# A change to a kernel

A Trainium2 kernel in raw Bass. Each change is traced through the code before it is run; then its result is given, and at the end why.

## The inputs

From the reference program:

~~~python
D_MODEL = 1024
BATCH = 1
SEQ = 2048
DEPTH = 1
HEAD_DIM = 64
A_HEADS = 8
B_HEADS = 8
B_KV_HEADS = 2
IDX_HEADS = 4
IDX_DIM = 64
TOPK_MAX = 256
WINDOW = 128
BLOCK = 128
N_BUCKETS = 32
MAX_DISTANCE = 128
D_FF = 3072
CONV_W = 3
LN_EPS = 1e-5
ALPHA = (2 * DEPTH) ** 0.25
BETA = (8 * DEPTH) ** -0.25
A_Q = A_HEADS * HEAD_DIM
A_KV = HEAD_DIM
IDX_Q = IDX_HEADS * IDX_DIM
IDX_K = IDX_DIM
IDX_W = IDX_HEADS
B_Q = B_HEADS * HEAD_DIM
B_KV = B_KV_HEADS * HEAD_DIM
GATE = 2 * D_MODEL
IN_SIZES = (A_Q, A_KV, A_KV, IDX_Q, IDX_K, IDX_W, B_Q, B_KV, B_KV, GATE)
IN_VALUE_SLOTS = (2, 8)
D_IN = sum(IN_SIZES)
SPLIT_POINTS = tuple(int(c) for c in np.cumsum(IN_SIZES)[:-1])
kernel_name = "hybrid_dsa_swa_sink_gated_deepnorm"
_drawn_inputs = setup_inputs
def setup_inputs(seed: int = 0) -> dict:
    key = jax.random.key(seed)
    ks = jax.random.split(key, 16)
    f32 = jnp.float32
    nrm = lambda k, shape, s: jax.random.normal(k, shape, f32) * s
    col_scale = jnp.concatenate([
        jnp.full((n,), BETA if idx in IN_VALUE_SLOTS else 1.0, f32)
        for idx, n in enumerate(IN_SIZES)])
    return {
        "x": nrm(ks[0], (BATCH, SEQ, D_MODEL), 1.0),
        "w_in": nrm(ks[1], (DEPTH, D_MODEL, D_IN), D_MODEL ** -0.5) * col_scale,
        "w_pa": nrm(ks[2], (DEPTH, A_Q, D_MODEL), A_Q ** -0.5 * BETA),
        "w_pb": nrm(ks[3], (DEPTH, B_Q, D_MODEL), B_Q ** -0.5 * BETA),
        "w_o": nrm(ks[4], (DEPTH, D_MODEL, D_MODEL), D_MODEL ** -0.5 * BETA),
        "attn_sinks": nrm(ks[5], (DEPTH, B_HEADS), 0.5),
        "rel_bias": nrm(ks[6], (N_BUCKETS, A_HEADS + B_HEADS), 0.5),
        "ln1_g": 1.0 + nrm(ks[7], (DEPTH, D_MODEL), 0.02),
        "ln1_b": nrm(ks[8], (DEPTH, D_MODEL), 0.02),
        "w_up": nrm(ks[9], (DEPTH, D_MODEL, 2 * D_FF), D_MODEL ** -0.5 * BETA),
        "conv_w": nrm(ks[10], (DEPTH, CONV_W, 2 * D_FF), CONV_W ** -0.5),
        "conv_b": nrm(ks[11], (DEPTH, 2 * D_FF), 0.02),
        "w_down": nrm(ks[12], (DEPTH, D_FF, D_MODEL), D_FF ** -0.5 * BETA),
        "ln2_g": 1.0 + nrm(ks[13], (DEPTH, D_MODEL), 0.02),
        "ln2_b": nrm(ks[14], (DEPTH, D_MODEL), 0.02),
    }
def setup_inputs(seed=0):
    import zlib
    import numpy as np
    out = dict(_drawn_inputs(seed))
    spreads = {}
    factors = {'w_pa': 4.281,
     'w_pb': 3.557,
     'w_o': 2.741,
     'attn_sinks': 29.528,
     'rel_bias': 7.048,
     'ln1_g': 7.754,
     'ln1_b': 8.184,
     'conv_b': 8.0,
     'ln2_g': 7.512,
     'ln2_b': 7.876}
    for name, (base, spread) in spreads.items():
        noise = np.random.default_rng([zlib.crc32(name.encode()), seed]).standard_normal(out[name].shape)
        drawn = base * np.exp(spread * noise) if base else spread * noise
        out[name] = __import__('jax').numpy.asarray(drawn.astype(out[name].dtype))
    for name, factor in factors.items():
        out[name] = (out[name] * factor).astype(out[name].dtype)
    return out
~~~

## The kernel

This version passes the check below. Parts that the changes do not touch are left out, as marked.

~~~python
from contextlib import ExitStack
import concourse.bass as bass
from concourse import mybir
ALU = mybir.AluOpType
ACT = mybir.ActivationFunctionType
AX = mybir.AxisListType
F32 = mybir.dt.float32
F32R = mybir.dt.float32r
BF16 = mybir.dt.bfloat16
I32 = mybir.dt.int32
P = 128
SEQ, DM, DH = 2048, 1024, 64
NB = SEQ // P
KT = DM // P
HEADS = 8
QW = HEADS * P
# ... lines 17 to 24 left out
D_IN = C_G + 2 * DM
NEG = -1.0e30
LOW = -3.0e38
CH = 512
NCH = SEQ // CH
BAND = 384
class Stage:
# ... lines 32 to 36 left out
    def __exit__(self, *a):
        done = self.ctx.__exit__(*a)
# ... lines 39 to 41 left out
    def sb(self, name, shape, dt):
        return self.ctx.enter_context(self.nc.sbuf_tensor(f"{self.name}_{name}", shape, dt))
    def ps(self, name, shape, dt=F32):
        return self.ctx.enter_context(self.nc.psum_tensor(f"{self.name}_{name}", shape, dt))
    def sem(self, name):
        self.sems.append(self.nc.alloc_semaphore(f"{self.name}_{name}"))
# ... lines 48 to 56 left out
def stage_front(nc, xt, w_idx, w_main, rel, onehot, zt, mask, bands, ident, sca, khh, near, nearq, kva):
    with Stage(nc, "frt") as s:
# ... lines 59 to 61 left out
        M, NA = len(blocks), 5
# ... lines 63 to 69 left out
        def first(name, shape, dt):
            return early.enter_context(nc.sbuf_tensor(f"frt_{name}", shape, dt))
# ... lines 72 to 100 left out
        junk = s.sb("junk", [P, 2, SEQ], BF16)
# ... lines 102 to 106 left out
        S = {n: s.sem(n) for n in names}
# ... lines 108 to 123 left out
        plan = [("x", 0, 0), ("iw", 0, 0), ("x", 0, 1), ("iw", 1, 0), ("x", 1, 0), ("x", 1, 1)]
# ... lines 125 to 188 left out
        def _(sp):
# ... lines 190 to 257 left out
        def _(pool):
# ... lines 259 to 287 left out
        def _(act):
            counts = 0
            for op, j, k in plan:
                if op == "x":
                    a, kk = j % 2, slice(4 * k, 4 * k + 4)
                    act.wait_ge(lx[a][k], 16 * (j // 2 + 1))
                    act.activation(xh[:, a, kk, :], xr[:, a, kk, :], ACT.Copy).then_inc(S["xhd" if j < 4 else "xhp"], 1)
                elif op == "iw":
                    act.wait_ge(S[f"iw{j}"], 16)
                    act.activation(ih[:, 4 * j:4 * j + 4, :], ir[:, 4 * j:4 * j + 4, :], ACT.Copy).then_inc(S["iwh"], 1)
                elif op == "w":
                    act.wait_ge(S[f"lw{j % RW}"], 16 * (j // RW + 1))
                    act.activation(wh[:, j % RW], wr[:, j % RW], ACT.Copy).then_inc(S["whd"], 1)
                elif op == "move":
                    t, cs = k, slice(j * CH, (j + 1) * CH)
                    act.wait_ge(S["cm"], 3 * j + t + 1)
                    if t < 2:
# ... lines 305 to 308 left out
                        act.activation(qst[DH:P, j % 2, 2 * t + 1, :], acc[DH:P, t, :], ACT.Copy).then_inc(S["iev"], 1)
                    else:
# ... lines 311 to 314 left out
                        act.activation(khh[DH:P, cs], acc[0:DH, t, :], ACT.Copy).then_inc(S["iev"], 1)
                elif op == "score":
                    n, c, w = work[j]
                    for h in range(IDX_HEADS):
                        act.wait_ge(S["dm"], IDX_HEADS * j + h + 1)
                        if j:
                            act.wait_ge(S["dd"], IDX_HEADS * (j - 1) + h + 1)
                        act.activation(rl[:, h, 0:w], dots[:, h, 0:w], ACT.Relu).then_inc(S["rd"], 1)
                elif op == "evict":
# ... lines 324 to 326 left out
                    act.activation(out[:, j % RO, :], acc[:, j % 4, :], ACT.Copy).then_inc(S["ev"], 1)
# ... lines 328 to 336 left out
        def _(dve):
# ... lines 338 to 357 left out
            def accumulate(g):
# ... lines 359 to 365 left out
                dve.tensor_scalar(o, rl[:, 0, 0:w], wi[:, n, 0:1], None, ALU.mult).then_inc(S["dd"], 1)
                for h in range(1, IDX_HEADS):
                    dve.wait_ge(S["rd"], IDX_HEADS * g + h + 1)
                    dve.wait_ge(S["dd"], IDX_HEADS * g + h)
                    dve.scalar_tensor_tensor(o, rl[:, h, 0:w], wi[:, n, h:h + 1], o, ALU.mult, ALU.add).then_inc(S["dd"], 1)
                if c * CH + w == (n + 1) * P:
                    dve.wait_ge(S["dd"], IDX_HEADS * (g + 1))
                    dve.tensor_tensor(o[:, w - P:w], o[:, w - P:w], tri[:], ALU.add).then_inc(S["dg"], 1)
            def begin():
                dve.wait_ge(S["dg"], M)
# ... lines 376 to 461 left out
        def _(pe):
# ... lines 463 to 504 left out
            for op, j, k in plan:
# ... lines 506 to 512 left out
                elif op == "wt":
# ... lines 514 to 516 left out
                    for n in range(4):
                        ins = pe.transpose(acc[:, 3, n * IDX_HEADS:(n + 1) * IDX_HEADS], wt[:, n * P:(n + 1) * P],
                                           ident[0:IDX_HEADS, 0:IDX_HEADS])
                    ins.then_inc(S["tr"], 1)
                elif op == "score":
                    score(j)
# ... lines 523 to 529 stand in the diff
        local = iter(range(NB))
        seq = [(1, next(local)) if o == "w" else (0, int(o)) for o in ORDER.split()]
        index = {b: i for i, b in enumerate(seq)}
        pairs = [2 if kind else n + 1 for kind, n in seq]
        first = [sum(pairs[:b]) for b in range(len(seq) + 1)]
        steps = [(b, i) for b in range(len(seq)) for i in range(pairs[b])]
# ... lines 536 to 542 stand in the diff
        ov = ps[:, 6:8, :].rearrange("p a b -> p (a b)")
# ... lines 544 to 550 stand in the diff
        NH, TH = 4, CH
        NS, TK, RS, RW, RQ = FT, 2 * CH, 8, 12, 8
        NK = SEQ // TK * NS
        ND = NH * NS
        PREP = (1, 0, 3, 2, 4, 5, 6)
        rank = {j: i for i, j in enumerate(PREP)}
        stat1, stat2, mv1, mv2, rstd1, rstd2, mhalf = (M[n] for n in ("stat1", "stat2", "mv1", "mv2", "rstd1", "rstd2", "mhalf"))
        woh, wor, wol, mh, mf, ml, xr, gb1, yh, yr, yl = (M[n] for n in ("woh", "wor", "wol", "mh", "mf", "ml", "xr", "gb1", "yh", "yr", "yl"))
        ph, pr, pl, sg = ([M[f"{n}{i}"] for i in range(R)] for n in ("ph", "pr", "pl", "sg"))
        acc, ur, cg = ([M[f"{n}{i}"] for i in range(2)] for n in ("acc", "ur", "cg"))
        uh, us, ul = ([M[f"{n}{i}"] for i in range(RS)] for n in ("uh", "us", "ul"))
        xh, xl = ([M[f"{n}{i}"] for i in range(7)] for n in ("xh", "xl"))
        wh, wr, wlo = ([M[f"{n}{i}"] for i in range(RW)] for n in ("wh", "wr", "wlo"))
        hh, hr, hl = ([M[f"{n}{i}"] for i in range(RQ)] for n in ("hh", "hr", "hl"))
        xw, xp, xd, uu, p5, s1, u2, cval, gb2, cw, cb, halo = (M[n] for n in ("xw", "xp", "xd", "uu", "p5", "s1", "u2", "cval", "gb2", "cw", "cb", "halo"))
        names = ("wr", "ws", "yld0", "yld1", "yr", "ys", "pr", "ps", "sgd", "ab", "md", "mr", "mu", "mo", "rd1", "dvl", "gb1",
                 "mhd", "ms1", "pw1", "od1", "gd",
                 "tr", "xhd", "xld", "cl", "gb2", "ul0", "ul1", "us", "uhd", "uld", "pm", "s1", "p4", "o1", "ob", "oc", "o2", "oe", "o3", "p5", "uz", "cs", "cv",
# ... lines 569 to 588 left out
        def drained(i):
            k, j = next((k, j) for k in range(max(0, i // 7 - 2), NK) for j in range(7) if used(k, j) == i)
            return ("s1", "o1", "p5", "p4", "ob", "o2", "oe")[j], k + 1
# ... lines 592 to 604 left out
                return "dt", (NS - 2) * q + i + 1
            return "db", 2 * TB * (q + 1)
        def sum_bank(j):
            return (5, 6, 7, 1, 2, 3, 4, 0)[j]
# ... lines 609 to 614 stand in the diff
            if kind:
                return [(h, 0) for h in range(0, HEADS, 2)]
            return [(h, c) for h in range(HEADS) for c in range(-(-(n + 1) * P // CH))]
        plan, later, pend = [], [], []
        for b, (kind, n) in enumerate(seq):
            pend.append([("q", b, 0)] + ([("kv", b, 0), ("vt", b, 0)] if kind else [])
                        + [("top", b, x) for x in tops_of(b)] + [("max", b, 0), ("spread", b, 0)])
        tick, nl, nv = 0, 0, 0
        asked, peaked, spread_at = {}, {}, {}
        def is_ready(op, b):
            n = seq[b][1]
            if op == "q":
                return b == len(asked) and (not asked or tick > asked[b - 1])
            if op == "kv":
                return n < 2 or nv >= first[index[1, n - 2] + 1]
# ... lines 630 to 636 left out
        while nv < len(steps):
            room, left = [], 2.2
            cur = steps[nl][0] if nl < len(steps) else len(seq)
            for b in range(min(len(seq), cur + NQ)):
                while pend[b] and left > 0.3 and is_ready(pend[b][0][0], b):
                    op, _, x = pend[b].pop(0)
# ... lines 643 to 654 left out
                    else:
                        left -= 0.2 + (0.5 if seq[b][0] else min(CH, (seq[b][1] + 1) * P - x[1] * CH) / 1024.0)
            can = nl < len(steps) and not pend[steps[nl][0]] and spread_at[steps[nl][0]] + 1 < tick
            if can:
                plan.append(("logits", *steps[nl]))
                nl += 1
            plan += room[:1]
            if nv < (nl - LAG if can else nl):
                b, i = steps[nv]
                plan.append(("values", b, (i, 0)))
                plan += room[1:2]
                plan.append(("values", b, (i, 1)))
                plan += room[2:]
                nv += 1
                if i == pairs[b] - 1:
                    done = [("invert", b, a) for a in range(4)] + [("scale", b, 0)]
# ... lines 671 to 687 stand in the diff
                where[(op, b, x)] = len(users)
                users.append((op, b, x))
        tops = [u for u in users if u[0] == "top"]
        top_no = {u: i for i, u in enumerate(tops)}
        top_end = [1 + max(top_no[("top", b, x)] for x in tops_of(b)) for b in range(len(seq))]
        q_order = [b for op, b, x in plan if op == "q"]
        assert q_order == list(range(len(seq)))
        @block.sync
        def _(sp):
            def load_queries(b):
                kind, n = seq[b]
                c0 = C_QB if kind else C_QA
                if b >= 2:
                    sp.wait_ge(S["qd"], b - 1)
                for half in range(2):
                    sp.dma_start(kr[half * DH:(half + 1) * DH, b % 2, :].rearrange("p (h q) -> p h q", h=HEADS),
                                 zt[c0:c0 + HEADS * DH, n * P:(n + 1) * P].rearrange("(h d) q -> d h q", d=DH)
                                 ).then_inc(S[f"lq{b % 2}"], 16)
                if not kind and n >= 2:
                    if n >= 5:
                        sp.wait_ge(S["std"], first[index[0, n - 3] + 1])
                    sp.dma_start(msk[:, n % 3, 0:(n + 1) * P], mask[n, :, 0:(n + 1) * P]).then_inc(S[f"lm{n % 3}"], 16)
            def load_near(n):
                if n >= 2:
                    sp.wait_ge(S["kd"], n - 1)
                    sp.wait_ge(S["vt"], n - 1)
                t0 = n * P
                for v in range(2):
                    for half in range(2):
                        sp.dma_start(kbr[half * DH:(half + 1) * DH, n % 2, v, :, v:P],
                                     zt[C_KB:C_KB + P, t0 + v:t0 + P].rearrange("(g d) t -> d g t", g=2)).then_inc(S[f"lb{n % 2}"], 16)
                    sp.dma_start(vbr[:, n % 2, v, v:P], zt[C_VB:C_VB + P, t0 + v:t0 + P]).then_inc(S[f"lb{n % 2}"], 16)
            def load_unit(u):
# ... lines 721 to 727 left out
                for a in range(2):
                    r0 = C_G + a * DM + m * P
                    sp.dma_start(sg[u % R][:, a, :], zt[r0:r0 + P, q * TQ:(q + 1) * TQ]).then_inc(gl[u % R], 16)
            def load_y(q):
                if q:
                    sp.wait_ge(T["ab"], KT * q)
                for a in range(2):
                    sp.dma_start(yr[:, a], yt[a, :, q * TQ:(q + 1) * TQ].rearrange("(k p) t -> p k t", p=P)).then_inc(T[f"yld{a}"], 16)
# ... lines 736 to 756 left out
            def load_rows(p, r):
# ... lines 758 to 762 left out
                if r in (0, 1, 5):
                    r0 = p * TK + (CH if r == 5 else 0)
                    rows = x1[r0:r0 + CH, (0 if r == 0 else CH):(CH if r == 0 else DM)]
                else:
                    rows = xs[p, {2: 0, 3: 1, 4: 2, 6: 3}[r]]
                sp.dma_start(xw[:, i % 2], rows.rearrange("(b p) c -> p b c", p=P)).then_inc(T[f"rl{i % 2}"], 16)
# ... lines 769 to 802 left out
                r0 = q * TH + b * P
                sp.wait_ge(T["od2"], q * TB + b + 1)
                sp.dma_start(out[r0:r0 + P, :], acc[q % 2][:, b, :]).then_inc(T[f"so{q % 2}"], 16)
            def store_y(b):
# ... lines 807 to 812 stand in the diff
                    sp.wait_ge(S[f"st{i}"], 16 * sum(1 for b in range(done_by + 1) if b % 2 == i))
                load_y(0)
                load_unit(0)
                sp.wait_ge(S["std"], first[-1])
                load_unit(1)
                load_unit(2)
            load_queries(0)
            sp.dma_start(snk[:], sinks.rearrange("(o h) -> o h", o=1).broadcast_to([P, HEADS])).then_inc(S["lsn"], 16)
            load_queries(1)
            sp.wait_ge(S["c1"], 2)
            load_near(0)
            load_near(1)
            for op, b, x in plan:
                if op == "q" and b + 2 < len(seq):
                    load_queries(b + 2)
                elif op == "vt" and seq[b][1] + 2 < NB:
# ... lines 829 to 834 stand in the diff
            load_out(0)
            for q in range(NQ):
                for m in range(KT):
                    u = KT * q + m
# ... lines 839 to 856 left out
                    if q == 0:
# ... lines 858 to 863 left out
                        if m >= 6:
                            sp.dma_start(gb1[:, m - 6, :], (ln1_g, ln1_b)[m - 6].broadcast_to([P, DM])).then_inc(T["gb1"], 16)
                    elif q == 1 and m == 6:
                        store_y(last_block)
                if q + 2 == NQ:
                    for i in (0, 1):
                        sp.wait_ge(S[f"st{i}"], 16 * NB)
# ... lines 871 to 878 left out
            sp.wait_ge(T["mo"], NB)
# ... lines 880 to 929 left out
            for i, v in enumerate((ln2_g, ln2_b)):
                sp.dma_start(gb2[:, i, :], v.broadcast_to([P, DM])).then_inc(T["gb2"], 16)
# ... lines 932 to 948 left out
        def _(pool):
# ... lines 950 to 959 left out
            pool.memset(f32(klo[DH:DH + HEADS]), 1.0).then_inc(S["c0"], 1)
            pool.wait_ge(S["c0"], 3)
            pool.wait_ge(S["bhd"], 1)
            pool.tensor_tensor(blo[:, 0], near[:, 0], f32(bhi[:, 0]), ALU.subtract).then_inc(S["bl0"], 1)
# ... lines 964 to 976 left out
            pool.memset(f32(klb[DH:P, 0:5]), 0.0).then_inc(S["c2"], 1)
            pool.wait_ge(S["c2"], 11)
            pool.memset(f32(klb[DH:DH + HEADS]), 1.0).then_inc(S["c2"], 1)
            pool.wait_ge(S["c2"], 12)
# ... lines 981 to 987 stand in the diff
                    k = first[b] + x
                    pool.wait_ge(S["ph"], k + 1)
                    pool.tensor_tensor(plo[:, k % PS, :], pf[:, k % PS, :], f32(phi[:, k % PS, :]), ALU.subtract).then_inc(S["pl"], 1)
                elif op == "scale":
                    scale(b)
            scale(last_block - 1)
# ... lines 994 to 1044 left out
        def _(act):
            def round_near(kind):
                if kind:
                    act.wait_ge(S["rnd"], 3)
                act.activation(bhi[:, kind], near[:, kind], ACT.Copy).then_inc(S["bhd"], 1)
            for half in range(2):
                act.activation(khh[half * DH:(half + 1) * DH], kva[0:DH], ACT.Copy).then_inc(S["kr"], 1)
            def queries(b):
                act.wait_ge(S[f"lq{b % 2}"], 32 * (b // 2 + 1))
                if b >= NQ:
                    act.wait_ge(S["std"], first[b - NQ + 1])
                act.activation(qst[:, b % NQ, :], kr[:, b % 2, :], ACT.Copy, scale=SCALE).then_inc(S["qr"], 1)
                act.activation(q2[:, b % NQ, :], kr[:, b % 2, :], ACT.Copy, scale=SCALE).then_inc(S["qr"], 1)
            def window_keys(n):
                act.wait_ge(S[f"lb{n % 2}"], 96 * (n // 2 + 1))
                if n >= 2:
                    act.wait_ge(S["std"], first[index[1, n - 2] + 1])
                act.activation(khb[:, n % 2], kbr[:, n % 2, 0], ACT.Copy)
                act.activation(khb[:, 2 + n % 3], kbr[:, n % 2, 1], ACT.Copy).then_inc(S["kh"], 1)
            def window_values(n):
                act.wait_ge(S["vt"], n + 1)
                if n >= 2:
                    act.wait_ge(S["pv"], first[index[1, n - 2] + 1])
                src = sq[:, where[("vt", index[1, n], 0)] % 2, 0:2 * P].rearrange("p (v g d) -> p v g d", v=2, g=2)
                act.activation(vhb[:, n % 2, :, 0:DH], src[:, 0], ACT.Copy)
                act.activation(vhb[:, 2 + n % 3, :, 0:DH], src[:, 1], ACT.Copy).then_inc(S["vh"], 1)
            def exponential(k):
                act.wait_ge(S["std"], k + 1)
# ... lines 1073 to 1077 left out
                if k >= PS:
                    act.wait_ge(S["pv"], k - PS + 1)
                act.activation(pf[:, k % PS, :], stp[:, k % 2, :], ACT.Exp).then_inc(S["ex"], 1)
                act.wait_ge(S["ex"], k + 1)
                act.activation(phi[:, k % PS, :], pf[:, k % PS, :], ACT.Copy).then_inc(S["ph"], 1)
            def evict(b):
                act.wait_ge(S["pv"], first[b + 1])
# ... lines 1085 to 1093 stand in the diff
                for t in range(4):
                    act.wait_ge(S["tp"], t + 1)
                    src = banks[:, t * CH:(t + 1) * CH].rearrange("p (n c) -> p n c", n=4)
                    act.activation(vhi[:, 4 * t:4 * t + 4, 0:DH], src[:, :, DH:P], ACT.Copy).then_inc(S["tpe"], 1)
            def weights(u):
                act.wait_ge(pld[u % R], 32 * (u // R + 1))
                act.activation(ph[u % R][:], pr[u % R][:], ACT.Copy).then_inc(T["pr"], 1)
                act.wait_ge(gl[u % R], 32 * (u // R + 1))
                act.activation(sg[u % R][:], sg[u % R][:], ACT.Sigmoid).then_inc(T["sgd"], 1)
            def inputs(q):
                if q:
                    act.wait_ge(T["ab"], KT * q)
                else:
                    act.wait_ge(S["pv"], first[widest + 1])
                for a in range(2):
                    act.wait_ge(T[f"yld{a}"], 16 * (q + 1))
                    act.activation(yh[:, a], yr[:, a], ACT.Copy).then_inc(T["yr"], 1)
# ... lines 1111 to 1132 left out
            for q in range(NQ):
                for m in range(KT):
# ... lines 1135 to 1139 left out
                    for o in out_at[m] if q == 0 else ():
                        act.wait_ge(wl[o], 16)
                        act.activation(woh[:, :, o * P:(o + 1) * P], wor[:, :, o * P:(o + 1) * P], ACT.Copy).then_inc(T["wr"], 1)
# ... lines 1143 to 1145 left out
                    act.activation(mh[:, m, :], mf[:, m, :], ACT.Copy).then_inc(T["mr"], 1)
                if q + 1 < NQ:
                    inputs(q + 1)
            def high(k, j):
# ... lines 1150 to 1158 left out
                act.activation(uh[slot(k, j)][:], src, ACT.Copy).then_inc(T["uhd"], 1)
            def high_x(p, r, half):
# ... lines 1161 to 1163 left out
                for b in (2 * half, 2 * half + 1):
                    n = TB * (7 * p + r) + b
                    act.wait_ge(T["tr"], n + 1)
                    act.activation(xh[r][:, :, b * P:(b + 1) * P], ps[:, turn_bank(n), :].rearrange("p (j f) -> p j f", j=4),
                                   ACT.Copy).then_inc(T["xhd"], 1)
            def keep_first(k):
# ... lines 1170 to 1172 left out
                act.activation(s1[:], ps[:, seat(k, 0), :], ACT.Copy).then_inc(T["s1"], 1)
            def keep_fifth(k):
# ... lines 1175 to 1177 left out
                act.activation(p5[:], ps[:, seat(k, 2), :], ACT.Copy).then_inc(T["p5"], 1)
            def keep_fourth(k):
# ... lines 1180 to 1182 left out
                act.activation(uu[:, 1, 2:CH + 2], ps[:, seat(k, 3), :], ACT.Copy).then_inc(T["p4"], 1)
# ... lines 1184 to 1198 left out
            def high_down(n):
                if has_load(n):
                    l, i = load_no(n), tile_of(n) % RW
                    act.wait_ge(wld[l % 4], 16 * (l // 4 + 1))
                    act.activation(wh[i][:], wr[i][:], ACT.Copy).then_inc(T["whd"], 1)
                act.wait_ge(hld[n % 4], 16 * (n // 4 + 1))
                act.activation(hh[n % RQ][:], hr[n % RQ][:], ACT.Copy).then_inc(T["hhd"], 1)
# ... lines 1206 to 1287 left out
        def _(dve):
# ... lines 1289 to 1300 left out
            dve.tensor_copy(bq[:, 0], nearq[:, 0]).then_inc(S["rnd"], 1)
            dve.tensor_copy(idb[:], ident[:]).then_inc(S["cst"], 1)
# ... lines 1303 to 1305 left out
            dve.tensor_copy(bq[:, 1], nearq[:, 1]).then_inc(S["rnd"], 1)
            dve.wait_ge(S["cst"], 2)
            def prepare():
                dve.wait_ge(S["lsn"], 16)
                dve.tensor_copy(near[0:1, 1, 1, :].rearrange("p (h q) -> p h q", h=HEADS),
                                snk[0:1].rearrange("p (h o) -> p h o", o=1).broadcast_to([1, HEADS, P])).then_inc(S["rnd"], 1)
                dve.wait_ge(S["kr"], 1)
                dve.tensor_tensor(klo[0:DH], kva[0:DH], f32(khh[0:DH]), ALU.subtract).then_inc(S["kdone"], 1)
                low_values()
                dve.tensor_copy(idr[:], ident[:]).then_inc(S["cst"], 1)
                dve.tensor_copy(irep[:].rearrange("p (a b) -> p a b", a=4),
                                ident[:].rearrange("p (a b) -> p a b", a=1).broadcast_to([P, 4, P])).then_inc(S["cst"], 1)
                dve.wait_ge(S["bhd"], 2)
                dve.tensor_tensor(blo[:, 1], near[:, 1], f32(bhi[:, 1]), ALU.subtract).then_inc(S["bl1"], 1)
            def top(b, x):
                kind, n = seq[b]
# ... lines 1322 to 1331 left out
                if n >= 2:
                    dve.wait_ge(S[f"lm{n % 3}"], 16 * ((n - 2) // 3 + 1))
# ... lines 1334 to 1339 left out
                dve.tensor_tensor_reduce(junk[:, i % 2, 0:w], sq[:, k, 0:w], m, 1.0, 4 * NEG, ALU.add, ALU.max,
                                         mx[:, b % 2, h, c:c + 1]).then_inc(S["sqr"], 1)
            def negmax(b):
                kind, n = seq[b]
                dve.wait_ge(S["sqr"], top_end[b])
                if kind:
                    dve.tensor_tensor(mm8[:, b % 2], mm8[:, b % 2], snk[:], ALU.max).then_inc(S["mmd"], 1)
                else:
                    dve.tensor_reduce(mm8[:, b % 2], mx[:, b % 2, :, 0:-(-(n + 1) * P // CH)], AX.X, ALU.max).then_inc(S["mmd"], 1)
            def spread(b):
                dve.wait_ge(S["nm"], b + 1)
                src = sq[0:HEADS, where[("spread", b, 0)] % 2, 0:P]
                dve.tensor_tensor(q2[DH:DH + HEADS, b % NQ, :].rearrange("p (h q) -> p h q", h=HEADS),
                                  src.rearrange("p (o q) -> p o q", o=1).broadcast_to([HEADS, HEADS, P]),
                                  own[0:HEADS].rearrange("p (h q) -> p h q", h=HEADS), ALU.mult).then_inc(S["q2d"], 1)
            def evict(b):
                dve.wait_ge(S["pv"], first[b + 1])
# ... lines 1357 to 1368 stand in the diff
                    dve.wait_ge(S["evd"], b + 1)
                dve.reciprocal(den[:, b % 2, x], den[:, b % 2, x]).then_inc(S["rc"], 1)
            ties = 0
            def tie(ins):
# ... lines 1373 to 1376 left out
            def weights(u):
                dve.wait_ge(T["pr"], u + 1)
                dve.tensor_tensor(pl[u % R][:], pr[u % R][:], f32(ph[u % R][:]), ALU.subtract).then_inc(T["ps"], 1)
# ... lines 1380 to 1397 left out
            def spread_of(o, stat, mv, b, done):
# ... lines 1399 to 1402 left out
                dve.tensor_scalar(mv[:, b, 1:2], mv[:, b, 1:2], EPS, None, ALU.add).then_inc(T[done], 1)
# ... lines 1404 to 1459 left out
            def sum_values(k):
# ... lines 1461 to 1464 left out
                dve.tensor_tensor(u2[:], ps[:, seat(k, 6), :], u2[:], ALU.add).then_inc(T["oe"], 1)
                dve.wait_ge(T["oe"], k + 1)
# ... lines 1467 to 1502 left out
            for op, b, x in plan:
                kind, n = seq[b]
# ... lines 1505 to 1678 left out
        def _(pe):
# ... lines 1680 to 1698 left out
            def top(b, x):
                kind, n = seq[b]
# ... lines 1701 to 1723 left out
            def operands(b, i):
                kind, n = seq[b]
# ... lines 1726 to 1730 left out
            def logits(b, i):
                kind, n = seq[b]
                k = first[b] + i
                near = (1 - i if kind else n - i) if kind or n - i < 2 else None
# ... lines 1735 to 1747 left out
                if k >= 2:
                    pe.wait_ge(S["ex"], k - 1)
# ... lines 1750 to 1755 left out
                pe.wait_ge(S["q2d"], b + 1)
                for g in range(2):
                    o = stp[:, k % 2, g * CH:(g + 1) * CH]
                    cols = slice(g * CH, (g + 1) * CH)
                    k1, k2, _, _ = operands(b, i)[g]
# ... lines 1761 to 1767 left out
                last.then_inc(S["std"], 1)
            def values(b, i, g):
                k = first[b] + i
                kind, n = seq[b]
                if g == 0:
                    pe.wait_ge(S["ph"], k + 1)
                    pe.wait_ge(S["pl"], k + 1)
# ... lines 1775 to 1778 left out
                if i == 0 and b:
                    if g == 0:
                        pe.wait_ge(S["eva"], b)
                    else:
                        pe.wait_ge(S["evd"], b)
                final = i == pairs[b] - 1
                cols = slice(g * CH, (g + 1) * CH)
                _, _, v1, v2 = operands(b, i)[g]
# ... lines 1787 to 1789 left out
                if g:
                    last.then_inc(S["pv"], 1)
            for op, b, x in plan:
# ... lines 1793 to 1801 left out
                elif op == "spread":
                    r = bank((op, b, x))
                    pe.wait_ge(S["mmd"], b + 1)
                    pe.transpose(sq[0:HEADS, r, 0:P], mm8[:, b % 2, :], ident[:]).then_inc(S["nm"], 1)
# ... lines 1806 to 1809 left out
            def turn(p, r, half):
# ... lines 1811 to 1814 left out
                elif p == 0 and r == 2:
                    pe.wait_ge(T["rd1"], NB)
# ... lines 1817 to 1847 left out
            def product(k, j):
# ... lines 1849 to 1855 left out
                elif i == 5:
                    pe.wait_ge(T["rd1"], NB)
# ... lines 1858 to 1870 left out
            pe.wait_ge(S["ex"], first[-1])
            for q in range(NQ):
                for m in range(KT):
                    products(KT * q + m)
                if q == 0:
                    pe.wait_ge(S["eva"], len(seq))
                    pe.wait_ge(S["evd"], len(seq))
# ... lines 1878 to 1890 left out
            pe.wait_ge(T["rd1"], NB - 2)
# ... lines 1892 to 1933 left out
                    last.then_inc(T["db"], 1)
def build(nc, x, xt, w_idx, w_main, w_pa, w_pb, w_o, attn_sinks, rel_bias, ln1_g, ln1_b, w_up, conv_w, conv_b, w_down, ln2_g, ln2_b,
          onehot, out):
    zt = nc.dram_tensor("zt", (D_IN, SEQ), F32).ap()
# ... lines 1938 to 1943 stand in the diff
    turns = ExitStack()
    def alias(*specs):
        held = [turns.enter_context(nc.sbuf_tensor(name, shape, dt)) for name, shape, dt in specs]
        turns.close()
        return held
    with nc.sbuf_tensor("ident", [P, P], F32) as ident:
        with nc.semaphore("idz") as idz, nc.semaphore("idd") as idd, nc.Block() as block:
            @block.gpsimd
            def _(pool):
                pool.memset(ident[:], 0.0).then_inc(idz, 1)
                pool.wait_ge(idz, 1)
                pool.affine_select(out=ident[:], in_=ident[:], pattern=[[-1, P]], compare_op=ALU.not_equal, fill=1.0,
                                   base=0, channel_multiplier=1).then_inc(idd, 1)
                pool.wait_ge(idd, 1)
        def place(name, kb, shape, dt):
            if kb:
                turns.enter_context(nc.sbuf_tensor(f"before_{name}", [P, int(256 * kb)], F32))
            M[name] = turns.enter_context(nc.sbuf_tensor(f"m_{name}", shape, dt))
            turns.close()
        M = {}
        for name, kb, shape, dt in [
                ("raw", 45.5, [P, 2, QW], F32), ("qst", 53.5, [P, 4, QW], F32R), ("q2", 69.5, [P, 4, QW], F32R),
                ("kbr", 85.5, [P, 2, 2, 2, P], F32), ("vbr", 89.5, [P, 2, 2, P], F32),
                ("khb", 91.5, [P, 6, 2, P], F32R), ("klb", 97.5, [P, 6, 2, P], F32R), ("vhb", 103.5, [P, 6, 2, P], F32R),
                ("vlb", 109.5, [P, 6, 2, P], F32R), ("bhi", 115.5, [P, 2, 2, QW], F32R), ("blo", 131.5, [P, 2, 2, QW], F32R),
# ... lines 1969 to 1975 stand in the diff
                ("mh", 64, [P, KT, CH], F32R), ("mf", 80, [P, KT, CH], F32), ("ml", 80, [P, KT, CH], F32R),
                ("xr", 48, [P, 4, DM], F32), ("gb1", 128, [P, 2, DM], F32),
                ("ph0", 193.75, [P, 2, 4, P], F32R), ("ph1", 136, [P, 2, 4, P], F32R), ("ph2", 140, [P, 2, 4, P], F32R),
                ("pr0", 197.75, [P, 2, 4, P], F32), ("pr1", 144, [P, 2, 4, P], F32), ("pr2", 148, [P, 2, 4, P], F32),
# ... lines 1980 to 2001 left out
        near, nearq = alias(("near", [P, 2, 2, QW], F32), ("nearq", [P, 2, HEADS, 2 * P], F32))
        pf, = alias(("pf", [P, 4, QW], F32))
        plo, phi, own = alias(("plo", [P, 4, QW], F32R), ("phi", [P, 4, QW], F32R), ("own", [P, QW], F32))
        with nc.sbuf_tensor("area", [P, area], F32):
            khh, = alias(("khh", [P, SEQ], F32R))
            kva, = alias(("kva", [P, SEQ], F32))
# ... lines 2008 to 2014 stand in the diff
    import numpy as np
    table = np.zeros((65, 2, BAND), np.float32)
    exact = NBUCKET // 2
    for i in range(BAND - 1):
# ... lines 2019 to 2030 left out
_INS = ["x", "w_in", "w_pa", "w_pb", "w_o", "attn_sinks", "rel_bias", "ln1_g", "ln1_b", "w_up", "conv_w", "conv_b",
        "w_down", "ln2_g", "ln2_b"]
def kernel(**inputs):
# ... lines 2034 to 2039 left out
    for name in _INS:
        a = _np.ascontiguousarray(inputs[name])
        if name == "w_in":
# ... lines 2043 to 2046 left out
            for part, v in parts.items():
                arrays[f"in_{part}_dram"] = _np.ascontiguousarray(v)
                args.append(nc.dram_tensor(f"in_{part}_dram", v.shape, F32, kind="ExternalInput").ap())
# ... lines 2050 to 2053 left out
        args.append(nc.dram_tensor(f"in_{name}_dram", a.shape, _mybir.dt.from_np(a.dtype), kind="ExternalInput").ap())
    arrays["in_onehot_dram"] = _onehot()
    args.append(nc.dram_tensor("in_onehot_dram", (65, 2, BAND), F32, kind="ExternalInput").ap())
# ... lines 2057 to 2060 left out
~~~

## The check

Each version is built for the chip and then run in the instruction-level simulator with its race detector on. The run must end, and the outputs must be finite and agree with the reference within bounds. A version can fail by a data race, a semaphore race, a deadlock, NaN or inf, wrong values, a read of memory that it has not written, or a refusal by the build. The simulator fills memory that was never written with NaN and refuses most reads of bytes that still belong to an earlier tile.

## Change 1, to the kernel above

~~~diff
--- before.py
+++ after.py
@@ -523,7 +523,7 @@
                 elif op == "main":
                     main(j, k)
 ORDER = "0 w 1 w 2 w 3 w 4 w 5 w 6 w 7 w 8 w 9 w 10 w 11 w 12 w 13 14 w 15 w w"
-def stage_rest(nc, zt, mask, sinks, yt, ident, near, nearq, kva, pf, plo, phi, own, y, den, M,
+def stage_rest(nc, zt, mask, sinks, yt, dn, ident, near, nearq, kva, pf, plo, phi, own, y, den, M,
                x_in, w_pa, w_pb, w_o, ln1_g, ln1_b, x1, xs, ht, w_up, conv_w, conv_b, w_down, ln2_g, ln2_b, out):
     with Stage(nc, "rs") as s:
         NQ, PS, LAG = 4, 4, 3
@@ -536,7 +536,7 @@
         kr, qst, q2, khh, klo, vhi, vlo = (M[n] for n in ("raw", "qst", "q2", "khh", "klo", "vhi", "vlo"))
         kbr, vbr, khb, klb, vhb, vlb = (M[n] for n in ("kbr", "vbr", "khb", "klb", "vhb", "vlb"))
         bhi, blo, bq, msk, cm, cms = (M[n] for n in ("bhi", "blo", "bq", "msk", "cm", "cms"))
-        idb, idr, irep, junk, mx, mm8, snk = (M[n] for n in ("idb", "idr", "irep", "junk", "mx", "mm8", "snk"))
+        idb, idr, irep, junk, mx, mm8, rc8, snk = (M[n] for n in ("idb", "idr", "irep", "junk", "mx", "mm8", "rc8", "snk"))
         ps = s.ps("ps", [P, 8, CH])
         stp = ps[:, 0:4, :].rearrange("p (a b) c -> p a (b c)", a=2)
         sq = ps[:, 4:6, :]
@@ -544,7 +544,7 @@
         banks = ps[:, 0:4, :].rearrange("p a b -> p (a b)")
         names = ("lsn", "rnd", "kr", "kdone", "tp", "tpe", "vdone", "bhd", "bl0", "bl1", "c0", "c1", "c2", "cmd", "cst",
                  "lq0", "lq1", "lm0", "lm1", "lm2", "lb0", "lb1", "qr", "qd", "kh", "kd", "vt", "vh", "vd", "sqd", "sqr", "dvl",
-                 "mmd", "nm", "q2d", "std", "ex", "ph", "pl", "pv", "eva", "evd", "rc", "yd", "st0", "st1")
+                 "mmd", "nm", "q2d", "std", "ex", "ph", "pl", "pv", "eva", "evd", "rc", "yd", "st0", "st1", "sm", "iv", "dd")
         S = {n: s.sem(f"a_{n}") for n in names}
         NQ, TQ, TB, R = 4, CH, 4, 3
         NU = NQ * KT
@@ -609,6 +609,7 @@
         block = s.block()
         widest = index[0, NB - 1]
         last_block = len(seq) - 1
+        by_row = len(seq) - 3
         done_by = max(index[kind, n] for kind in range(2) for n in range(TQ // P))
         def tops_of(b):
             kind, n = seq[b]
@@ -671,17 +672,18 @@
                     if b == len(seq) - 1:
                         plan += held
                     plan.append(("finish", b, 0))
-                    if b < len(seq) - 3:
-                        later += done
-                    elif b == len(seq) - 3:
-                        later += done[:2]
+                    if b < by_row:
+                        later += [(tick + 1, ("invert", b, 0)), (tick + 3, ("scale", b, 0))]
+                    elif b == by_row:
+                        later += [(tick, op) for op in done[:2]]
                         held = done[2:]
             else:
                 plan += room[1:]
-            plan += later[:2]
-            later = later[2:]
+            due = [e for e in later if e[0] <= tick][:2]
+            plan += [op for _, op in due]
+            later = [e for e in later if e not in due]
             tick += 1
-        plan += later
+        plan += [op for _, op in later]
         users, where = [], {}
         for op, b, x in plan:
             if op in ("top", "spread", "vt"):
@@ -807,6 +809,18 @@
                 kind, n = seq[b]
                 sp.wait_ge(S["yd"], b + 1)
                 sp.dma_start(yt[kind, :, n * P:(n + 1) * P].rearrange("(a p) q -> p a q", p=P), y[:, b % 2]).then_inc(S[f"st{b % 2}"], 16)
+            def move_sums(b):
+                sp.wait_ge(S["eva"], b + 1)
+                sp.dma_start(rc8[0:DH, b % 2, :], den[DH:DH + 1, b % 2].rearrange("p a q -> p (a q)")).then_inc(S["sm"], 16)
+                sp.wait_ge(S["evd"], b + 1)
+                sp.dma_start(rc8[DH:P, b % 2, :], den[P - 32:P - 31, b % 2].rearrange("p a q -> p (a q)")).then_inc(S["sm"], 16)
+            def spread_inverses(b):
+                sp.wait_ge(S["rc"], b + 1)
+                sp.dma_start(dn[b].rearrange("(p c) -> p c", p=P), rc8[:, b % 2, :]).then_inc(S["iv"], 16)
+                sp.wait_ge(S["iv"], 16 * (b + 1))
+                for e in range(2):
+                    sp.dma_start(den[e * DH:(e + 1) * DH, b % 2],
+                                 dn[b:b + 1].rearrange("o (a e q) -> o a e q", a=4, e=2)[:, :, e, :].broadcast_to([DH, 4, P])).then_inc(S["dd"], 16)
             def begin_tail():
                 sp.wait_ge(S["std"], first[widest + 1])
                 for i in (0, 1):
@@ -829,6 +843,10 @@
                     load_near(seq[b][1] + 2)
                 elif op == "values" and b == widest and x == (NB - 1, 1):
                     begin_tail()
+                elif op == "finish" and b < by_row:
+                    move_sums(b)
+                elif op == "invert" and b < by_row:
+                    spread_inverses(b)
                 elif op == "scale":
                     store_y(b)
             sp.wait_ge(S["pv"], first[-1])
@@ -981,7 +999,10 @@
             def scale(b):
                 pool.wait_ge(S["eva"], b + 1)
                 pool.wait_ge(S["evd"], b + 1)
-                pool.wait_ge(S["rc"], 4 * (b + 1))
+                if b < by_row:
+                    pool.wait_ge(S["dd"], 32 * (b + 1))
+                else:
+                    pool.wait_ge(S["rc"], by_row + 4 * (b - by_row + 1))
                 pool.tensor_tensor(y[:, b % 2], y[:, b % 2], den[:, b % 2], ALU.mult).then_inc(S["yd"], 1)
             for op, b, x in plan:
                 if op == "logits":
@@ -1085,9 +1106,12 @@
                 if b >= 2:
                     act.wait_ge(S[f"st{b % 2}"], 16 * (b // 2))
                 oe = ov[:, 0:CH].rearrange("p (a e q) -> p a e q", a=2, e=2)
+                if b < by_row:
+                    act.activation(den[DH:DH + 1, b % 2].rearrange("p a q -> p (a q)"), ov[DH:DH + 1, 0:CH], ACT.Copy)
                 for e in range(2):
                     rows = slice(e * DH, (e + 1) * DH)
-                    act.activation(den[rows, b % 2, 0:2], oe[DH:P, :, e, :], ACT.Copy)
+                    if b >= by_row:
+                        act.activation(den[rows, b % 2, 0:2], oe[DH:P, :, e, :], ACT.Copy)
                     last = act.activation(y[rows, b % 2, 0:2], oe[0:DH, :, e, :], ACT.Copy)
                 last.then_inc(S["eva"], 1)
             def round_values():
@@ -1357,12 +1381,19 @@
                 if b >= 2:
                     dve.wait_ge(S[f"st{b % 2}"], 16 * (b // 2))
                 oe = ov[:, CH:QW].rearrange("p (a e q) -> p a e q", a=2, e=2)
+                if b < by_row:
+                    dve.tensor_copy(den[P - 32:P - 31, b % 2].rearrange("p a q -> p (a q)"), ov[P - 32:P - 31, CH:QW])
                 for e in range(2):
                     rows = slice(e * DH, (e + 1) * DH)
-                    dve.tensor_copy(den[rows, b % 2, 2:4], oe[DH:P, :, e, :])
+                    if b >= by_row:
+                        dve.tensor_copy(den[rows, b % 2, 2:4], oe[DH:P, :, e, :])
                     last = dve.tensor_copy(y[rows, b % 2, 2:4], oe[0:DH, :, e, :])
                 last.then_inc(S["evd"], 1)
             def invert(b, x):
+                if b < by_row:
+                    dve.wait_ge(S["sm"], 32 * (b + 1))
+                    dve.reciprocal(rc8[:, b % 2, :], rc8[:, b % 2, :]).then_inc(S["rc"], 1)
+                    return
                 if x < 2:
                     dve.wait_ge(S["eva"], b + 1)
                 else:
@@ -1938,6 +1969,7 @@
     mask = nc.dram_tensor("mask", (NB, P, SEQ), BF16).ap()
     bands = nc.dram_tensor("bands", (2, 16, P, BAND), F32).ap()
     yt = nc.dram_tensor("yt", (2, HEADS * DH, SEQ), F32).ap()
+    dn = nc.dram_tensor("dn", (2 * NB, QW), F32).ap()
     x1 = nc.dram_tensor("x1", (SEQ, DM), F32).ap()
     xs = nc.dram_tensor("xs", (2, 4, CH, CH), F32).ap()
     ht = nc.dram_tensor("ht", (DFF, SEQ), F32).ap()
@@ -1969,7 +2001,7 @@
                 ("bq", 147.5, [P, 2, HEADS, 2 * P], BF16), ("cm", 155.5, [P, 2 * P], BF16), ("cms", 156, [P, P], BF16),
                 ("idb", 156.25, [P, P], BF16), ("idr", 156.5, [P, P], F32R), ("irep", 157.5, [P, CH], BF16),
                 ("junk", 159, [P, 2, CH], BF16), ("mx", 161, [P, 2, HEADS, NCH], F32),
-                ("mm8", 161.25, [P, 2, HEADS], F32), ("snk", 161.5, [P, HEADS], F32),
+                ("mm8", 161.25, [P, 2, HEADS], F32), ("rc8", 161.375, [P, 2, HEADS], F32), ("snk", 161.5, [P, HEADS], F32),
                 ("khh", 161.75, [P, SEQ], F32R), ("klo", 169.75, [P, SEQ], F32R), ("vhi", 177.75, [P, NB, P], F32R),
                 ("vlo", 185.75, [P, NB, P], F32R), ("msk", 193.75, [P, 3, SEQ], BF16),
                 ("woh", 0, [P, KT, DM], F32R), ("wor", 96, [P, KT, DM], F32), ("wol", 96, [P, KT, DM], F32R),
@@ -2008,7 +2040,7 @@
             y, den = alias(("y", [P, 2, 4, P], F32), ("den", [P, 2, 4, P], F32))
             with nc.sbuf_tensor("strip", [P, SEQ], F32):
                 stage_front(nc, xt, w_idx, w_main, rel_bias, onehot, zt, mask, bands, ident, sca, khh, near, nearq, kva)
-                stage_rest(nc, zt, mask, attn_sinks[0], yt, ident, near, nearq, kva, pf, plo, phi, own, y, den, M,
+                stage_rest(nc, zt, mask, attn_sinks[0], yt, dn, ident, near, nearq, kva, pf, plo, phi, own, y, den, M,
                            x[0], w_pa[0], w_pb[0], w_o[0], ln1_g, ln1_b, x1, xs, ht, w_up[0], conv_w[0], conv_b[0], w_down[0], ln2_g, ln2_b, out[0])
 def _onehot():
     import math
~~~

### Trace

1. Hunks in order.
   - `stage_rest` gains the DRAM argument `dn`.
   - `rc8` is read from `M`.
   - Semaphores `sm`, `iv`, `dd` are added.
   - `by_row = len(seq) - 3` is defined.
   - The plan's `later` list becomes timed: one invert and one scale per block with `b < by_row`.
   - SP gains `move_sums` and `spread_inverses`, called at "finish" and "invert".
   - Pool `scale` waits on `dd` or on a recounted `rc`.
   - ACT evicts den row 64 only; DVE evicts den row 96 only, and inverts `rc8`.
   - `dn` is (32, 1024) F32, and `rc8` sits at 161.375 KiB.

2. Constants. ORDER gives 26 tokens for 0..12 each with a w, then 13, 14, w, 15, w, w: 32 blocks. So `by_row` = 29, which is n=15, equal to `widest`. Blocks 0..28 use the new path.

3. Do the values go to the right heads? The old code copied `oe[DH:P]`, 64 rows, into each head's 64 den rows, so rows 64..127 of `ov` must all carry the same sum; row 64 and row 96 are two of them. `ov[64, 0:512]` holds heads 0..3 as (a e q), and `ov[96, 512:1024]` holds heads 4..7. The first DMA puts 512 values into `rc8[0:64]` (64 x 8), the second into `rc8[64:128]`. Then `dn[b]` with index p*8+c is flat: 0..511 for heads 0..3, 512..1023 for heads 4..7. The read `"o (a e q) -> o a e q"` with a=4, e=2 takes head 2a+e into rows e*64.., a = 0..3, which is how y is laid out (`y[rows, b % 2, 0:2]` and `2:4`). Correct.

4. Operands. ACT reads one partition at 64 from bank 6; DVE reads one at 96 from bank 7; both write SBUF on the same partition. Different banks, so ACT and DVE do not collide, and PE's g=0 and g=1 values still wait on `eva` and `evd`. The move DMAs have shapes [64, 8] and [1, 512], equal in element count, with each SBUF side's partitions in dim 0. The Trainium skill does not say that the two sides must have the same shape. The `dn` broadcast is a repeated source, which is allowed.

5. Space for `rc8`: 2*8*4 = 64 bytes. `mm8` ends at 161.25 KiB + 64 B = 161.3125; `rc8` covers 161.375..161.4375; `snk` starts at 161.5. The offset times 256 is 41312, an integer. No printed neighbour overlaps, and its last use is block 28, before the tail loads that begin at block 29. Every byte is written by the two move DMAs before the reciprocal reads it.

6. Can `sm` be met by another block's DMAs? DVE waits `32 * (b + 1)`; SP would have to issue `move_sums(b+1)` before block b's pair landed. In the plan, finish b at tick t puts invert at t+1. Only block 0 has one pair (n=0); every later block has at least two, so finish b+1 is at t+2 or later. SP thus meets `spread_inverses(b)`, with `rc >= b+1`, before `move_sums(b+1)`, and that `rc` follows DVE's `sm` wait. First trips: finish 0 at t, invert 0 at t+1, finish 1 at t+2 or later. Closed.

7. Can `dd` be met early? Pool waits `32 * (b + 1)`; the next block's spreads follow invert b+1, at t+3 or later. Scale b is due at t+3 and was put into `later` before invert b+1, so it comes first, and SP's `store_y(b)` waits `yd >= b+1`, which follows `dd`. At most two entries are due on one tick (scale b, invert b+1), so `[:2]` builds no backlog. Closed by `sp.wait_ge(S["yd"], b + 1)`.

8. Reuse. `den[:, b%2]` is overwritten by evict b+2, which waits `st` 16*((b+2)//2): store b follows Pool's multiply, which follows both spreads. The spreads overwrite rows 64 and 96 after the move DMAs read them, through `sm`, DVE, `rc`, SP. `rc8[:, b%2]` is reread into `dn` and SP itself waits `iv` before going on, so the move for b+2 cannot overtake it. `dn[b]` is written, then `iv >= 16*(b+1)`, then read: the completion wait that the Trainium skill's DMA page demands between dependent DMAs is there.

9. `rc` recount. Blocks 0..28 add one each: 29. Block 29 adds four: 33, and `by_row + 4 * (29 - 29 + 1)` is 33. Block 30 gives 37, block 31 gives 41. These agree.

10. Does SP now block something in a cycle? SP runs in plan order, and Pool's scale and DVE's invert now need SP to arrive. Its waits at "finish", "invert" and "scale" look at ops earlier or equal in the plan. `load_near` looks at `kd` and `vt` of the same block. The `load_queries` mask wait is the suspect: `std` of block `index[0, n - 3]`, all steps. In the alternating part that is b-4 for issue block b, and "q" of b is planned only when `cur >= b - 3`, so those logits are already in the plan. Closed there.

11. The two odd spots: n=14 (idx 27) issued at q 25 waits for idx 22, which is b-3; n=15 (idx 29) at q 27 waits for idx 24. Block 22 may then still have logits later in the plan. If invert 21 were also later than q 25, Pool would stick, `pl` would stop, and PE could not finish block 22's logits. When does q 25 come? Room is handed out by ascending b, and block 24 has 32 tops costing 0.7 (c=0..2) or 0.325: about 19.4, near nine ticks at 2.2 each. Block 24 becomes eligible at `cur` 21, two ticks before block 25, so q 25 falls about seven or more ticks into block 22, while finish 21 comes about three or four ticks in, and its scale three later. Close, but q 25 appears to come after. The same holds for q 27 and block 26, 8*2.55 = 20.4. The readiness rule for tops lies in left-out lines, so this margin cannot be fully fixed.

12. Tail. `begin_tail` makes SP wait for all `std` at block 29's last values; every finish, invert and scale below 29 lies before that in the plan, as block 29 has 16 steps. Inverts 0 and 1 of block 29 use (tick, op), due at once, and do not involve SP.

13. Weighing. Data, counts and ordering close on every printed line. The riskiest new access is the spread into den over rows that the move DMAs still read, closed by `sp.wait_ge(S["rc"], b + 1)`. The remaining doubt is the SP wait of step 11, which would be a deadlock. The forecast is a pass.

Verdict before the run: it passes the check (chance of passing: 75 in 100).

### Result

The version deadlocked.

~~~text
DeadlockException: Deadlock detected!
simulate(): machine quiescent with 9 timeline(s) still parked — deadlock:
  Core 0: DVE waits for SP, SP waits for PE, PE waits for DVE.
  Core 0: DVE is stuck at I-15096 (Reciprocal, kernel.py:1395): rs_a_sm (Sem148) is 672 and must be >= 704. SP I-7890 (DMACopy, kernel.py:814) would add 16, but comes 4 instructions after I-7883, where SP is stuck; 15 more instructions would add to it.
  Core 0: SP is stuck at I-7883 (DMACopy, kernel.py:711): rs_a_std (Sem137) is 93 and must be >= 100. PE I-22611 (Matmult, kernel.py:1795) would add 1, but comes 11 instructions after I-22597, where PE is stuck; 74 more instructions would add to it.
  Core 0: PE is stuck at I-22597 (EventSemaphore, just before kernel.py:1750): rs_a_sqr (Sem132) is 247 and must be >= 248. DVE I-34116 (ISA, kernel.py:1364) would add 1, but comes 3 instructions after I-15096, where DVE is stuck; 136 more instructions would add to it.
  Core 0: ACT is stuck at I-11043 (EventSemaphore, just before kernel.py:1101): rs_a_std (Sem137) is 93 and must be >= 94. PE I-22611 (Matmult, kernel.py:1795) would add 1, but comes 11 instructions after I-22597, where PE is stuck; 74 more instructions would add to it.
  Core 0: PL is stuck at I-9413 (TensorTensor, kernel.py:1006): rs_a_dd (Sem150) is 640 and must be >= 672. SP I-7887 (DMACopy, kernel.py
~~~

## Trying a fix

Step 11 named this wait, but its estimate of q 25 is wrong. SP stands at the mask load for n=14 (block 27, issued at q 25), needing `std` 100 = `first[23]`; PE has 93, five of block 22's twelve steps. PE needs `sqr` 248 from a DVE top behind invert 21. DVE needs `sm` 704 = 32 * 22, but SP's `move_sums(21)` comes after q 25. Pool needs `dd` 672, block 20's spreads; its line is cut at the SP line number. The change made DVE and Pool wait for SP. Here SP's mask load must wait only on logits planned earlier. Moving the mask load one "q" later, to q b-1, supplies that: q 26 needs `cur` 23, and q 28 (n=15, waiting for block 24) needs `cur` 25. Query loads stay where they were.

~~~diff
--- before.py
+++ after.py
@@ -706,4 +706,6 @@
                                  zt[c0:c0 + HEADS * DH, n * P:(n + 1) * P].rearrange("(h d) q -> d h q", d=DH)
                                  ).then_inc(S[f"lq{b % 2}"], 16)
+            def load_mask(b):
+                kind, n = seq[b]
                 if not kind and n >= 2:
                     if n >= 5:
@@ -838,6 +840,9 @@
             load_near(1)
             for op, b, x in plan:
-                if op == "q" and b + 2 < len(seq):
-                    load_queries(b + 2)
+                if op == "q":
+                    if b + 2 < len(seq):
+                        load_queries(b + 2)
+                    if b + 1 < len(seq):
+                        load_mask(b + 1)
                 elif op == "vt" and seq[b][1] + 2 < NB:
                     load_near(seq[b][1] + 2)
~~~

Every mask wait now names a block at most b-5, whose logits are all planned before q b-1, so SP cannot hold up `move_sums` there. Each mask is still issued before the first top of its block, in the same order and with the same `lm` counts and slot guard. No space is added. What remains is a fault in the tail, blocks 29 to 31, which the first run never reached. A pass is likely. Chance of passing: 84 in 100.

The patched version passed the check.

The patched version passed: the deadlock is gone and no fault showed in blocks 29 to 31; it was not run on a chip. The patch cures the fault. It gives up one "q" of prefetch lead for every mask, also for n = 2 to 4, which have no `std` wait, and for masks whose wait was already safe. The new lead covers n=15 too; the first run had not reached that wait.

## Why change 1 failed

The rule comes from the code and the message: a queue must not wait for work that needs its own later instructions. The mask wait also stood in the passing kernel. There DVE's `invert` waited only for `eva` or `evd`, and Pool's `scale` for `eva`, `evd` and `rc`, so neither needed SP to pass it. The evicts before them did wait for SP through `st`, but only for the store two blocks back; for block 21 that is store 19, planned before finish 20. A chip would hang likewise (not run); the Trainium skill's DMA page puts semaphore waits on the issuing sequencer before dispatch.

The trace in hindsight. Step 11 found the right wait, but drew the cycle through Pool's `scale` and `pl`; the reported one runs through DVE's `invert` and `sqr`. It kept a doubt but leaned to a pass on "q 25 falls about seven or more ticks into block 22", which is false, assuming that block 24's tops would be ready on every tick and use up the 2.2 budget. The printed rule for "q" is only `b == len(asked) and (not asked or tick > asked[b - 1])`, and "q" stands first in each `pend[b]`. So q 25 can be taken once `cur` is 22, q 24 lies on an earlier tick and budget remains.

With `LAG` 3, the tick that plans logits step 88 can plan values step 85, which finishes block 20. Finish 21 is two values steps later, and no printed line forces q 25 behind it, so the order needed proof. The message fits q 25 likely one tick after finish 20, ahead of that tick's `due`, which holds invert 20.

Step 13's "Data, counts and ordering close on every printed line" contradicts step 11's own doubt.

To carry over. When a change makes compute engines depend on a DMA queue, check each older wait on that queue against the plan order: the work it waits for must not need later instructions of the same queue. A scheduling estimate does not close such a wait.
